# A change to a kernel

A Trainium2 kernel in raw Bass. Each change is traced through the code before it is run; then its result is given, and at the end why.

## The inputs

From the reference program:

~~~python
D_MODEL = 1024
BATCH = 1
SEQ = 256
DEPTH = 2
N_MEM = 256
HEAD_DIM = 64
ROPE_THETA = 500000.0
ROPE_FRACTION = 4
RMS_EPS = 1e-6
NEG_INF = -1e30
TINY = 1e-20
DSA_HEADS = 8
DSA_IDX_HEADS = 8
DSA_IDX_DIM = 32
DSA_TOPK = 256
DSA_QBLOCK = 128
MOBA_HEADS = 8
MOBA_BLOCK = 256
MOBA_TOPK = 3
MOBA_QBLOCK = 32
NSA_HEADS = 16
NSA_GROUPS = 4
NSA_CMP_LEN = 32
NSA_CMP_STRIDE = 16
NSA_SEL_LEN = 64
NSA_SEL_TOPK = 16
NSA_WINDOW = 512
NSA_QBLOCK = 32
NSA_FORCE = 1e4
MEM_HEADS = 4
MEM_HEAD_DIM = 128
D_FF = ((8 * D_MODEL + 3 * 256 - 1) // (3 * 256)) * 256
AB_SIZES = (DSA_HEADS * HEAD_DIM, HEAD_DIM, HEAD_DIM, DSA_IDX_HEADS * DSA_IDX_DIM, DSA_IDX_DIM, DSA_IDX_HEADS, MOBA_HEADS * HEAD_DIM, MOBA_HEADS * HEAD_DIM, MOBA_HEADS * HEAD_DIM)
AB_WIDTH = sum(AB_SIZES)
AB_MIX_WIDTH = (DSA_HEADS + MOBA_HEADS) * HEAD_DIM
C_SIZES = (NSA_HEADS * HEAD_DIM,) + (NSA_GROUPS * HEAD_DIM,) * 6 + (NSA_HEADS * 3,)
C_WIDTH = sum(C_SIZES)
C_MIX_WIDTH = NSA_HEADS * HEAD_DIM
def setup_inputs(seed=0):
    out = dict(first_inputs(seed))
    for name, value in second_inputs(seed + 1).items():
        if name != "x":
            out[name + "_2"] = value
    return out
def setup_inputs(seed=0):
    import zlib
    import numpy as np
    out = dict(_drawn_inputs(seed))
    spreads = {}
    factors = {'norm_mem': 8.0,
     'norm_mem_src': 7.384,
     'dsa_q_norm': 8.0,
     'dsa_k_norm': 8.0,
     'moba_q_norm': 8.0,
     'moba_k_norm': 8.0,
     'nsa_q_norm': 8.0,
     'nsa_kcmp_norm': 8.0,
     'nsa_ksel_norm': 8.0,
     'nsa_kwin_norm': 8.0,
     'nsa_cmp_pos_k': 7.731,
     'mem_q_norm': 8.0,
     'mem_k_norm': 8.0,
     'gm_ln_b_2': 20.39,
     'mla_q_norm_g_2': 8.0,
     'mla_kv_norm_g_2': 4.918,
     'hg_norm_g_2': 23.431,
     'ffn_norm_g_2': 3.654,
     'gm_ln_g_2': 8.0,
     'gm_b_s_2': 2.682,
     'ff_conv_b_2': 8.0}
    for name, (base, spread) in spreads.items():
        noise = np.random.default_rng([zlib.crc32(name.encode()), seed]).standard_normal(out[name].shape)
        drawn = base * np.exp(spread * noise) if base else spread * noise
        out[name] = jnp.asarray(drawn.astype(out[name].dtype))
    for name, factor in factors.items():
        out[name] = (out[name] * factor).astype(out[name].dtype)
    return out
~~~

## The kernel

This version passes the check below. Parts that the changes do not touch are left out, as marked.

~~~python
from contextlib import ExitStack
import numpy as np
import concourse.bass as bass
from concourse import mybir
F32 = mybir.dt.float32
I32 = mybir.dt.int32
ALU = mybir.AluOpType
ACT = mybir.ActivationFunctionType
AX_X = mybir.AxisListType.X
P = 128
TOK = 256
TT = TOK // P
D = 1024
# ... lines 14 to 17 left out
REMOVED = -3e38
# ... lines 19 to 199 left out
def build(nc, stream, adaw_d, crow_d, xin, memin, cols_d, rows_d, gmrows_d, gmws_d, cmpw_d, consts_d, pos_d, out_d):
    with ExitStack() as ctx:
# ... lines 202 to 218 left out
        att_s = sb("att_s", [P, 3, 3, 2])
# ... lines 220 to 230 left out
        def sem(name):
            if name not in sems:
                sems[name] = ctx.enter_context(nc.semaphore(name))
            return sems[name]
# ... lines 235 to 275 left out
        w1k, w1v = view(HID, CMP_LEN, HD), view(HID + 2048, CMP_LEN, HD)
        w2 = view(HID + 4096, 2, HD)
        h1 = view(HID + 4224, 2, NSA_GROUPS, N_CMP)
        kcmp_tm = view(HID + 4352, 2, HD)
        kcmpT = view(HID + 4480, NSA_GROUPS * N_CMP)
        vcmp = view(HID + 4544, NSA_GROUPS, HD)
        blk = view(PB, 2, 2, CMP_LEN, N_CMP)
        gm_v = view(TM, TT, GM_INNER)
        gm_u = view(HID, GM_INNER // P, TOK)
        gm_lng, gm_lnb = view(QT, GM_INNER), view(QT + 2048, GM_INNER)
        gm_bs = view(QT + 4096, GM_GROUPS, P)
        gm_ws = view(QT + 5120, GM_GROUPS, P)
        cqT, ckvT = view(HID, 2, TOK), view(HID + 512, TOK)
        krT = view(KWT, TOK)
        ybuf = view(TM, 4, TOK)
        hg_q, hg_k, hg_b, hg_e = (view(2048 * i, 8, TOK) for i in range(4))
        hg_Q, hg_K, hg_g = (view(2048 * i, 8, TOK) for i in range(4, 7))
        hg_e2 = view(20352, 8, TOK)
        hg_Q2, hg_K2 = view(22528, 8, TOK), view(24576, 8, TOK)
        hg_es, hg_Qs, hg_Ks = (hg_e, hg_e2), (hg_Q, hg_Q2), (hg_K, hg_K2)
        hg_v = view(2048 * 7, TT, 1024)
        hg_W, hg_T, hg_E = view(2048 * 6, 2, 4, DK // 2, P), view(20352, 4, DK // 2, P), view(22528, 2, 8, P)
        hg_a = view(2048 * 8, 3, HG_HEADS, P)
        HGB = (5, 6, 7, 4)
        hg_lb = view(2048 * 8 + 3584, 8, DK)
        hg_o, hg_o2 = view(2048 * 2, TT, 1024), view(2048 * 3, TT, 1024)
        HG_OB, HG_TB = (3, 2, 5, 6), (7, 4)
        units = []
        def add_units(tag, pairs, make):
            first = len(units)
            for pair in range(pairs):
                for qt in range(TT):
                    units.append(make(pair, qt))
            return first, len(units)
        def dsa_unit(pair, qt):
            nk = P * (qt + 1)
            return dict(qt=qt, nk=nk, scale=HD ** -0.5, mask=selmask[:, qt, 0:nk], gate=None, dv=HD,
                        s=[[(qT[HD * e:HD * e + HD, pair, qt * P:qt * P + P], kT[HD * e:HD * e + HD, 0, 0:nk])]
                           for e in range(2)],
                        v=[[tm[:, kt, AB_V:AB_V + HD] for kt in range(qt + 1)]] * 2,
                        out=oT[:, pair, qt * P:qt * P + P], add=False)
        def moba_unit(pair, qt):
            nk = P * (qt + 1)
            return dict(qt=qt, nk=nk, scale=HD ** -0.5, mask=causal[:, qt, 0:nk], gate=None, dv=HD,
                        s=[[(qT[HD * e:HD * e + HD, 4 + pair, qt * P:qt * P + P],
                             kT[HD * e:HD * e + HD, 1 + pair, 0:nk])] for e in range(2)],
                        v=[[tm[:, kt, AB_BV + HD * (2 * pair + e):AB_BV + HD * (2 * pair + e + 1)]
                            for kt in range(qt + 1)] for e in range(2)],
                        out=oT[:, 4 + pair, qt * P:qt * P + P], add=False)
        def nsa_units(kind):
            def make(pair, qt):
                g = pair // 2
                gate = [stat[:, 5 + qt, 3 * (2 * pair + e) + kind:3 * (2 * pair + e) + kind + 1] for e in range(2)]
                if kind == 0:
                    return dict(qt=qt, nk=N_CMP, scale=HD ** -0.5, mask=cmpmask[:, qt, 0:N_CMP], gate=gate, dv=HD,
                                s=[[(qT[HD * e:HD * e + HD, pair, qt * P:qt * P + P],
                                     kcmpT[HD * e:HD * e + HD, g * N_CMP:g * N_CMP + N_CMP])] for e in range(2)],
                                v=[[vcmp[0:N_CMP, g, :]]] * 2, out=oT[:, pair, qt * P:qt * P + P], add=False)
                nk = P * (qt + 1)
                keys, v0 = (kT, NS_VS) if kind == 1 else (kwT, NS_VW)
                return dict(qt=qt, nk=nk, scale=HD ** -0.5, mask=causal[:, qt, 0:nk], gate=gate, dv=HD,
                            s=[[(qrT[HD * e:HD * e + HD, pair, qt * P:qt * P + P],
                                 keys[HD * e:HD * e + HD, g, 0:nk])] for e in range(2)],
                            v=[[tm[:, kt, v0 + HD * g:v0 + HD * g + HD] for kt in range(qt + 1)]] * 2,
                            out=oT[:, pair, qt * P:qt * P + P], add=True)
            return make
        def mem_unit(pair, qt):
            return dict(qt=qt, nk=TOK, scale=MEM_DIM ** -0.5, mask=None, gate=None, dv=MEM_DIM,
                        s=[[(qT[:, 2 * pair + e, qt * P:qt * P + P], kT[:, 2 * pair + e, :])] for e in range(2)],
                        v=[[tm[:, kt, 512 + MEM_DIM * (2 * pair + e):512 + MEM_DIM * (2 * pair + e + 1)]
                            for kt in range(TT)] for e in range(2)],
                        out=oT[:, 2 * pair:2 * pair + 2, qt * P:qt * P + P], add=False)
        def mla_unit(pair, qt):
            nk = P * (qt + 1)
            s = []
            for e in range(2):
                hd = 2 * pair + e
                s.append([(qT[:, hd, qt * P:qt * P + P], kT[:, hd, 0:nk]),
                          (qrT[HD * e:HD * e + HD, pair, qt * P:qt * P + P], krT[HD * e:HD * e + HD, 0:nk])])
            return dict(qt=qt, nk=nk, scale=192 ** -0.5, mask=causal[:, qt, 0:nk], gate=None, dv=P, s=s,
# ... lines 356 to 361 stand in the diff
        U_NSA = [add_units("nsa", 8, nsa_units(kind)) for kind in range(3)]
        U_MEM1 = add_units("mem1", 2, mem_unit)
        U_MLA = add_units("mla", 4, mla_unit)
        def pair_jobs(c0, n, dst, d0):
            out = []
            for i in range(0, n, 2):
                m = min(2, n - i)
                out.append(dict(srcs=[tm[:, t, c0 + P * (i + j):c0 + P * (i + j + 1)] for j in range(m)
                                      for t in range(TT)], dst=dst[:, d0 + i:d0 + i + m, :]))
            return out
        turn_sets, n_turn = {}, [0]
        def add_turns(name, jobs):
            turn_sets[name] = (n_turn[0], jobs)
            n_turn[0] += len(jobs)
        dupk = view(HID + 1600, TT, 2 * HD)
        dupi = view(HID + 1856, TT, 4 * IDX_DIM)
        dupn = view(OT, TT, 8, 2 * HD)
        dupr = view(HID + 768, TT, 2 * HD)
        add_turns("idx", [dict(srcs=[tm[:, t, AB_IQ + P * j:AB_IQ + P * j + P] for j in range(2) for t in range(TT)],
                               dst=qrT[:, 0:2, :]),
                          dict(srcs=[dupi[:, t, :] for t in range(TT)], dst=qrT[:, 2:3, :])])
        add_turns("ab0", pair_jobs(AB_Q, 4, qT, 0) + [dict(srcs=[dupk[:, t, :] for t in range(TT)], dst=kT[:, 0:1, :])])
        add_turns("ab1", pair_jobs(AB_BQ, 4, qT, 4))
        add_turns("ab2", pair_jobs(AB_BK, 4, kT, 1))
        for i in range(2):
            add_turns(f"memk{i}", pair_jobs(0, 4, kT, 0))
            add_turns(f"memq{i}", pair_jobs(1024, 4, qT, 0))
            if i == 0:
                add_turns("nsa_c", pair_jobs(NS_KC, 4, qrT, 0))
                add_turns("nsa_q", pair_jobs(NS_Q, 8, qT, 0))
                add_turns("nsa_k", [dict(srcs=[dupn[:, t, g + j, :] for j in range(2) for t in range(TT)],
                                         dst=(kT if g < 4 else kwT)[:, g % 4:g % 4 + 2, :]) for g in range(0, 8, 2)])
                add_turns("nsa_qr", pair_jobs(NS_Q, 8, qrT, 0))
        add_turns("mla_q", pair_jobs(0, 2, view(HID, 3, TOK), 0))
        add_turns("mla_kv", [dict(srcs=[tm[:, t, 256:384] for t in range(TT)], dst=view(HID, 3, TOK)[:, 2:3, :])])
        add_turns("mla_kr", [dict(srcs=[dupr[:, t, :] for t in range(TT)], dst=krT.unsqueeze(1))])
        add_turns("mla_qr", pair_jobs(512, 4, qrT, 0))
        NORMS = {}
        for name in (["mix0", "mem", "mem0", "ffn0", "mix1", "mem1", "ffn1"]
                     + [f"{n}2_{i}" for i in range(LAYERS2) for n in ("mix", "ffn")] + ["final"]):
            NORMS[name] = len(NORMS)
        H_DONE, n_h = {}, 0
        for name in NORMS:
            if name != "mem":
                H_DONE[name] = n_h
                n_h += TT * DK
        SHIFTED = {}
        for i in range(LAYERS2):
            for n in ("mix", "ffn"):
                SHIFTED[f"{n}2_{i}"] = len(SHIFTED)
        WHOLE = ("mix0", "mem")
        ROOTS, SQUARES, ADDED, TAILS = {}, {}, {}, {}
        n_root = n_square = n_added = n_tail = 0
        for name in NORMS:
            ROOTS[name], SQUARES[name], ADDED[name], TAILS[name] = n_root, n_square, n_added, n_tail
            n_root += 1 if name in WHOLE else TT
            n_square += DK if name in WHOLE else DK + TAIL
            n_added += 0 if name in WHOLE else DK - TAIL - 1 + TT
            n_tail += 0 if name in WHOLE else TAIL
        SOURCE = {"mem0": "ab_out", "ffn0": "memo0", "mix1": "down0", "mem1": "nsa_out", "ffn1": "memo1",
                  "mix2_0": "down1", "final": f"cdown{LAYERS2 - 1}"}
        for i in range(LAYERS2):
            SOURCE[f"ffn2_{i}"] = (f"gm_out{i}", "mla_o", "hg_o")[i % 3]
            if i:
                SOURCE[f"mix2_{i}"] = f"cdown{i - 1}"
        HALF_FREED = {}
        for name, source in SOURCE.items():
            lin = PLAN[source]
            for n in range(TAIL):
                HALF_FREED[FREER[lin.g0 + lin.groups - TAIL + n][1]] = TAILS[name] + n + 1
        MOVING_SUMS, n_sums = {}, 0
        for lin in PLAN.values():
            if lin.kind == "V":
                MOVING_SUMS[lin.name] = n_sums
                n_sums += 1
            if lin.kind == "S" and not lin.name.startswith("gm_u") and lin.name != "hg_q":
                MOVING_SUMS[lin.name] = n_sums
                n_sums += len(lin.ktiles)
        DOWN_GROUP = [lin.g0 + p + 1 for lin in PLAN.values() if lin.kind == "S" and not lin.grows
                      for p in range(len(lin.pairs))]
# ... lines 442 to 533 left out
        def _(pe):
# ... lines 535 to 826 left out
            def projection_ahead(name, last_unit, early, late):
# ... lines 828 to 830 left out
                def more(count):
                    for n, k in steps[done[0]:done[0] + count]:
                        if done[0] == 0:
                            pe.wait_ge(sem("scores_read"), last_unit)
# ... lines 835 to 844 left out
            def attention(first, last_unit, between=None, operands=None, behind=None, drain=None):
                if behind is None:
                    behind = 1 if between is None else 0
                def scores(u):
                    un = units[u]
                    if operands is not None:
                        operands(u)
                    if u >= 2:
                        pe.wait_ge(sem("scores_read"), u - 1)
                    for e in range(2):
                        parts = un["s"][e]
                        for i, (q, k) in enumerate(parts):
                            ins = mm(spair[u % 2][:, e, 0:un["nk"]], q, k, i == 0, i == len(parts) - 1)
                    ins.then_inc(sem("scores_done"), 1)
                def turn_p(u):
                    un = units[u]
                    nk = un["nk"]
# ... lines 862 to 865 left out
                    if nk < P:
                        for e in range(2):
                            ins = mm(tb[0:nk, e * TOK:e * TOK + P], pb[:, u % 3, e, 0:nk], ident, True, True)
                    else:
                        for e in range(2):
                            for kt in range(nk // P):
# ... lines 872 to 874 left out
                def values(u):
                    un = units[u]
                    kp = min(un["nk"], P)
# ... lines 878 to 883 left out
                    for e in range(2):
                        vs = un["v"][e]
                        out = ob[HD * e:HD * e + HD, 0:P] if un["dv"] == HD else ob[:, e * P:e * P + P]
# ... lines 887 to 1171 left out
                for r in range(RING):
                    sp.wait_ge(sem("slab_used"), n * RING + (r + 1))
                    sp.dma_start(ring[:, r * SLAB * P:(r + 1) * SLAB * P],
                                 stream[bass.ds(n * RING + (RING + r), 1)].rearrange("a p n -> (a p) n")
                                 ).then_inc(sem(f"slab_in{r}"), 16)
            for d in range(whole, SLABS):
                sp.wait_ge(sem("slab_used"), d - RING + 1)
                r = d % RING
                sp.dma_start(ring[:, r * SLAB * P:(r + 1) * SLAB * P], stream[d]).then_inc(sem(f"slab_in{r}"), 16)
            quarter = DK // 2
            for n in range(2 * TT):
                ks, ts = slice(n % 2 * quarter, n % 2 * quarter + quarter), HALVES[n // 2]
                sp.wait_ge(sem("out_ready"), n + 1)
                sp.dma_start(out_d[:, ks, ts], h[:, ks, ts]).then_inc(sem("out_done"), 16)
            sp.wait_ge(sem("out_done"), 32 * TT)
        @block.scalar
        def _(act):
            seq = [0]
            def link(ins):
                seq[0] += 1
                ins.then_inc(sem("act_chain"), 1)
                act.wait_ge(sem("act_chain"), seq[0])
            def root(name, cols, i):
                act.wait_ge(sem("sum_done"), ROOTS[name] + i + 1)
                if ROOTS[name]:
                    act.wait_ge(sem("rstd_read"), ROOTS[name])
                nc.scalar.activation(rstd[:, 0, cols], banks[SUMB][:, cols], ACT.Sqrt, bias=EPS_COL,
                                     scale=1.0 / D).then_inc(sem("root_done"), 1)
            def whole_squares(name, src, dst):
                if name == "mem":
                    act.wait_ge(sem("mem_in"), 16)
                if name == "mix0":
                    act.wait_ge(sem("x_in"), 16)
                for k in range(DK):
                    if name == "mix0" and k == DK // 2:
                        act.wait_ge(sem("x_in2"), 16)
                    nc.scalar.activation(dst[:, k, :], src[:, k, :], ACT.Square).then_inc(sem("sq_done"), 1)
                root(name, slice(0, TOK), 0)
            def first_copy(g, e):
                act.wait_ge(sem("mm_done"), g + 1)
                nc.scalar.copy(e[:, 7, :], banks[USED[g][0]][:, 0:P]).then_inc(sem("first_copied"), 1)
            def squares(name, shift=None, ebuf=None):
                lin = PLAN[SOURCE[name]]
                late = lin.g0 + lin.groups - DK
                for k in range(DK - TAIL):
                    g = lin.g0 + (k // 2 if lin.kind == "S" else k)
                    if lin.kind == "S" and k % 2 == 0:
                        first_copy(g, ebuf[:, k // 2 % 2])
                    act.wait_ge(sem("freed_dve"), FREER[g][1])
                    nc.scalar.activation(h[:, k, :], x[:, k, :], ACT.Square).then_inc(sem("sq_done"), 1)
                for i in range(TT):
                    for n in range(TAIL):
                        k = DK - TAIL + n
                        if i == 0:
                            act.wait_ge(sem("x_half"), TAILS[name] + n + 1)
                        else:
                            act.wait_ge(sem("freed_dve"), FREER[late + k][1])
                        nc.scalar.activation(h[:, k, HALVES[i]], x[:, k, HALVES[i]], ACT.Square
                                             ).then_inc(sem("sq_done"), 1)
                    root(name, HALVES[i], i)
                    for k in range(DK if shift is not None else 0):
                        act.wait_ge(sem("h_scaled"), DK * (TT * SHIFTED[name] + i) + k + 1)
                        nc.scalar.activation(h[:, k, HALVES[i]], h[:, k, HALVES[i]], ACT.Identity,
                                             bias=shift[:, k:k + 1]).then_inc(sem("h_done"), 1)
            def turn_copies(name):
                first, jobs = turn_sets[name]
                for j, job in enumerate(jobs, first):
                    act.wait_ge(sem("turned"), j + 1)
                    n = len(job["srcs"])
                    nc.scalar.copy(job["dst"], banks[TB[j % 2]][:, 0:n * P].rearrange("p (a t) -> p a t", t=TOK)
                                   ).then_inc(sem("turn_copied"), 1)
            def memory_out(i, n):
                lin = PLAN[f"memk{i}" if n < 2 else f"memva{i}"]
                g, c, w = lin.g0 + n % 2, 512 * (n // 2), lin.N * P
                act.wait_ge(sem("mm_done"), g + 1)
                nc.scalar.copy(tm[:, n % 2, c:c + w], banks[SPARE][:, 0:w]).then_inc(sem("freed_act"), 1)
            def attention(first, last_unit, between=None):
                def probs(u):
                    un = units[u]
                    act.wait_ge(sem("max_done"), u + 1)
# ... lines 1252 to 1257 stand in the diff
                    un = units[u]
                    nk = un["nk"]
                    act.wait_ge(sem("pT_done"), u + 1)
                    if u >= 2:
                        act.wait_ge(sem("o_done"), u - 1)
                    tb = banks[TB[0 if between is not None else u % 2]]
                    if nk == TOK:
                        ins = nc.scalar.copy(pT[:, u % 2, :, :].rearrange("p a q -> p (a q)"), tb[:, :])
                    else:
                        kp = min(nk, P)
                        ins = nc.scalar.copy(pT[0:kp, u % 2, 0:4:2, :],
                                             tb[0:kp, :].rearrange("p (a q) -> p a q", a=4)[:, 0:4:2, :])
                    ins.then_inc(sem("pT_copied"), 1)
                for i in range(first, last_unit + 2):
                    if i < last_unit:
                        probs(i)
                    if i - 2 >= first:
                        copy_p(i - 2)
                    if between is not None:
                        between(i - first)
            def roots(before, value, src, n, scale, after):
                act.wait_ge(sem(before), value)
                nc.scalar.activation(src, src, ACT.Sqrt, bias=EPS_COL[0:n], scale=scale).then_inc(sem(after), 1)
            def gates(name, ebuf):
                lin = PLAN[name]
                act.wait_ge(sem("mm_done"), lin.g0 + 1)
                nc.scalar.activation(hid[:, 0, :], banks[USED[lin.g0][0]][:, 0:TOK], ACT.Silu
                                     ).then_inc(sem("freed_act"), 1)
                for t in range(1, FT):
                    first_copy(lin.g0 + 1 + t, ebuf[:, t % 2])
                    act.wait_ge(sem("freed_dve"), FREER[lin.g0 + 1 + t][1])
                    nc.scalar.activation(hid[:, t, :], ebuf[:, t % 2, 0:2, :].rearrange("p a q -> p (a q)"), ACT.Silu
                                         ).then_inc(sem("gated"), 1)
            def conv(i):
                lin = PLAN[f"cup{i}"]
                paired = {ns[0]: g for ns, _, g in lin.pairs}
                tapped = sum(len(PLAN[f"cup{j}"].pairs) for j in range(i))
                def first_tap(t, w):
                    n = t + FT * w
                    if t >= 2:
                        act.wait_ge(sem("hid_done" if w else "conv_gate"), FT * i + t - 1)
                    if t in paired:
                        act.wait_ge(sem("freed_dve"), FREER[paired[t]][1])
                        e = list(paired).index(t) % 2
                        source = high[:, e, 2 * w:2 * w + 2, :].rearrange("p a q -> p (a q)")
                    else:
                        act.wait_ge(sem("mm_done"), lin.at[n] + 1)
                        source = banks[USED[lin.at[n]][0]][:, 0:TOK]
                    nc.scalar.activation(ybuf[:, (2 * t + w) % 4, :], source, ACT.Identity,
                                         bias=col(f"conv_b{i}", n), scale=col(f"conv_w{i}", 2 * 2 * FT + n)
                                         ).then_inc(sem("conv_first"), 1)
                def gate(t):
                    if t in paired:
                        act.wait_ge(sem("pair_tapped"), 2 * (tapped + list(paired).index(t)) + 1)
                    else:
                        act.wait_ge(sem("freed_dve"), FREER[lin.at[t]][1])
                    nc.scalar.activation(hid[:, t, :], ybuf[:, 2 * t % 4, :], ACT.Silu).then_inc(sem("conv_gate"), 1)
                for t in range(FT + 1):
                    if t in paired:
                        first_copy(paired[t], high[:, list(paired).index(t) % 2])
                    if t >= 1:
                        gate(t - 1)
                    if t < FT:
                        first_tap(t, 0)
                        first_tap(t, 1)
            EPS_COL = stat[:, 0, 0:1]
            def memory_root(i):
                roots("memk_sums", i + 1, stat[:, 1, 0:TT * MEM_HEADS], P, 1.0 / MEM_DIM, "memk_root")
            def memory(i, norm):
                for t in range(TT):
                    roots("memq_sums", TT * i + t + 1, stat[:, 2, t * MEM_HEADS:(t + 1) * MEM_HEADS], P,
                          1.0 / MEM_DIM, "memq_root")
                turn_copies(f"memq{i}")
                attention(*(U_MEM0, U_MEM1)[i])
                squares(norm)
            def body():
                act.wait_ge(sem("eps_done"), 1)
                nc.scalar.activation(stat[:, 0, 1:2], EPS_COL, ACT.Square)
                whole_squares("mix0", x, h)
                whole_squares("mem", memT, mT)
# ... lines 1338 to 1408 left out
                for i in range(LAYERS2):
                    if i % 3 == 0:
# ... lines 1411 to 1413 left out
                        for t in range(TT):
                            act.wait_ge(sem("mm_done"), lin.g0 + t + 1)
                            nc.scalar.activation(gm_v[:, t, 0:512], banks[USED[lin.g0 + t][0]][:, :], gelu,
                                                 accum_out=stat[:, 3, 4 * t:4 * t + 1]).then_inc(sem("freed_act"), 1)
                        for u, (_, g) in enumerate(lin.panels):
# ... lines 1419 to 1421 left out
                            for t in range(TT):
                                at = 4 * t + u + 1
                                nc.scalar.activation(
                                    gm_v[:, t, 512 * (u + 1):512 * (u + 2)].rearrange("p (a q) -> p a q", a=2),
                                    wide[:, t:4:2, :], gelu, accum_out=stat[:, 3, at:at + 1]).then_inc(sem("gm_gelu"), 1)
                        def deviations(t):
                            if t == 0:
                                act.wait_ge(sem("gm_mean"), 1 + n3)
                            for c in range(2):
# ... lines 1431 to 1433 left out
                                nc.scalar.activation(gm_junk[c], gm_v[:, t, 1024 * c:1024 * c + 1024], ACT.Square,
                                                     bias=stat[:, 4, 2 + t:3 + t], accum_out=stat[:, 3, at:at + 1]
# ... lines 1436 to 1493 left out
                    else:
# ... lines 1495 to 1532 left out
                        for q4 in range(2):
# ... lines 1534 to 1540 left out
                            nc.scalar.activation(r, r, ACT.Sqrt, bias=EPS_COL, scale=1.0 / P).then_inc(sem("hg_root"), 1)
# ... lines 1542 to 1551 left out
        def _(dve):
# ... lines 1553 to 1707 left out
            def moving_sums(src, dst, j, w):
                b = src[:, 2 * j:2 * (j + w), :].rearrange("p (j a) t -> p j a t", a=2)
                b11, b12, b21, b22 = (b[:, :, a, HALVES[i]] for a in range(2) for i in range(TT))
                t1, t2, t3, t4 = (dst[:, i, j:j + w, :] for i in range(4))
                V.tensor_tensor(t3, b22, b12, ALU.subtract)
                link(V.tensor_tensor(t1, b12, b11, ALU.subtract))
                link(V.tensor_tensor(t2, b22, t1, ALU.subtract))
                V.tensor_tensor(t4, b21, t2, ALU.subtract).then_inc(sem("moving_summed"), 1)
            def combined_first(g, e):
                dve.wait_ge(sem("first_copied"), FIRST[g])
                one = banks[USED[g][0]].rearrange("p (s q) -> p s q", q=P)
                return chained(V.tensor_tensor(e[:, 0:5:4, :], one[:, 1:3, :], e[:, 7:8, :].broadcast_to([P, 2, P]),
                                               ALU.add))
            def combined_second(g, e, first):
                after(first)
                two = banks[USED[g][1]].rearrange("p (s q) -> p s q", q=P)
                return chained(V.tensor_tensor(e[:, 5:7, :], two[:, 0:2, :], e[:, 4:5, :].broadcast_to([P, 2, P]),
                                               ALU.add))
            def combined_last(g, e, second):
                after(second)
                two = banks[USED[g][1]].rearrange("p (s q) -> p s q", q=P)
                V.tensor_tensor(e[:, 3, :], two[:, 0, :], e[:, 6, :], ALU.add)
                return V.tensor_tensor(e[:, 1:3, :], two[:, 2:4, :], e[:, 5:7, :], ALU.add)
            def combined(g, e):
                dve.wait_ge(sem("first_copied"), FIRST[g])
                one, two = (banks[b].rearrange("p (s q) -> p s q", q=P) for b in USED[g])
                link(V.tensor_tensor(e[:, 0:5:4, :], one[:, 1:3, :], e[:, 7:8, :].broadcast_to([P, 2, P]), ALU.add))
                link(V.tensor_tensor(e[:, 5:7, :], two[:, 0:2, :], e[:, 4:5, :].broadcast_to([P, 2, P]), ALU.add))
                V.tensor_tensor(e[:, 3, :], two[:, 0, :], e[:, 6, :], ALU.add)
                return V.tensor_tensor(e[:, 1:3, :], two[:, 2:4, :], e[:, 5:7, :], ALU.add)
            def evacuate(name, dst, after=None):
                lin = PLAN[name]
                for n in range(lin.groups):
                    g = lin.g0 + n
                    dve.wait_ge(sem("mm_done"), g + 1)
                    if lin.kind == "T":
                        w = min(4, lin.N - n // 2 * 4) * P
                        V.tensor_copy(dst(n % 2, n // 2 * 512, w), banks[g % 2][:, 0:w]).then_inc(sem("freed_dve"), 1)
                    else:
                        V.tensor_copy(dst(n), banks[g % 2][:, 0:TOK]).then_inc(sem("freed_dve"), 1)
                    if after is not None:
                        after(n)
            def head_sums(name, src, heads, dim, sq, sums, signal):
                lin = PLAN[name]
                dve.wait_ge(sem("freed_dve"), FREER[lin.g0 + lin.groups - 1][1])
                link(V.tensor_tensor(sq, src, src, ALU.mult))
                V.tensor_reduce(sums, sq.rearrange("p t (h d) -> p t h d", d=dim), AX_X, ALU.add
                                ).then_inc(sem(signal), 1)
            def head_scale(src, heads, dim, sums, root, value, gain):
                dve.wait_ge(sem(root), value)
                link(V.reciprocal(sums, sums))
                v = src.rearrange("p t (h d) -> p t h d", d=dim)
                for t in range(TT):
                    link(V.tensor_tensor(v[:, t], v[:, t],
                                         sums[:, t * heads:(t + 1) * heads].unsqueeze(2).broadcast_to([P, heads, dim]),
                                         ALU.mult))
                link(V.tensor_tensor(src, src, gain, ALU.mult))
            def rotate(src, heads, dim, rot, f0, tmp):
                for t in range(TT):
                    rotate_at(t, src[:, t, :], heads, dim, rot, f0, tmp)
            def rotate_at(t, src, heads, dim, rot, f0, tmp):
                half = rot // 2
                v = src.rearrange("p (h d) -> p h d", d=dim)
                a, b = v[:, :, 0:half], v[:, :, half:rot]
                c = rope[:, 0, t, f0:f0 + half].unsqueeze(1).broadcast_to([P, heads, half])
                s = rope[:, 1, t, f0:f0 + half].unsqueeze(1).broadcast_to([P, heads, half])
                n = heads * half
                w = [tmp[:, i * n:(i + 1) * n].rearrange("p (h d) -> p h d", d=half) for i in range(4)]
                V.tensor_tensor(w[0], a, c, ALU.mult)
                V.tensor_tensor(w[1], b, s, ALU.mult)
                V.tensor_tensor(w[2], b, c, ALU.mult)
                link(V.tensor_tensor(w[3], a, s, ALU.mult))
                V.tensor_tensor(a, w[0], w[1], ALU.subtract)
                link(V.tensor_tensor(b, w[2], w[3], ALU.add))
            def attention(first, last_unit, between=None):
                def maxima(u):
                    un = units[u]
                    nk = un["nk"]
                    s = spair[u % 2][:, :, 0:nk]
                    p = pb[:, u % 3, :, 0:nk]
# ... lines 1788 to 1793 stand in the diff
                        ins = V.scalar_tensor_tensor(p, s, un["scale"],
                                                     un["mask"].unsqueeze(1).broadcast_to([P, 2, nk]),
                                                     ALU.mult, ALU.add)
                    ins.then_inc(sem("scores_read"), 1)
                    dve.wait_ge(sem("scores_read"), u + 1)
                    V.tensor_reduce(att_s[:, u % 3, 0, :], p, AX_X, ALU.max, negate=True).then_inc(sem("max_done"), 1)
                def weights(u):
                    un = units[u]
                    dve.wait_ge(sem("exp_done"), u + 1)
                    r = att_s[:, u % 3, 2, :]
                    link(V.reciprocal(r, att_s[:, u % 3, 1, :]))
                    for e in range(2):
                        p = pb[:, u % 3, e, 0:un["nk"]]
                        if un["gate"] is None:
                            ins = V.tensor_scalar(p, p, r[:, e:e + 1], None, ALU.mult)
                        else:
                            ins = V.tensor_scalar(p, p, r[:, e:e + 1], un["gate"][e], ALU.mult, ALU.mult)
                    ins.then_inc(sem("p_done"), 1)
                def outputs(u):
                    un = units[u]
                    dve.wait_ge(sem("o_done"), u + 1)
                    ob = banks[OB[u % 2]]
                    src = ob[:, 0:P] if un["dv"] == HD else ob[:, 0:TOK].rearrange("p (e q) -> p e q", e=2)
                    if un["add"]:
                        dve.wait_ge(sem("o_read"), u + 1 - 2 * TT * NSA_GROUPS)
                        ins = V.tensor_tensor(un["out"], src, un["out"], ALU.add)
                    else:
                        ins = V.tensor_copy(un["out"], src)
                    ins.then_inc(sem("o_read"), 1)
                for i in range(first, last_unit + 4):
                    if i < last_unit:
                        maxima(i)
                    if first <= i - 1 < last_unit:
                        weights(i - 1)
                    if i - 4 >= first:
                        outputs(i - 4)
                    if between is not None:
                        between(i - first)
            def up_tiles(i, early=None):
                lin = PLAN[f"up{i}"]
                ebuf = (low, high)[i]
                dve.wait_ge(sem("h_done"), H_DONE[f"ffn{i}"] + TT * DK)
                moving_sums(h, upT[i], 0, DK // 2)
                up_weights()
                dve.wait_ge(sem("mm_done"), lin.g0 + 2)
                dve.wait_ge(sem("freed_act"), FREER[lin.g0][1])
                V.tensor_tensor(hid[:, 0, :], banks[USED[lin.g0 + 1][0]][:, 0:TOK], hid[:, 0, :], ALU.mult
                                ).then_inc(sem("freed_dve"), 1)
                ada_tile()
                def gated(t):
                    dve.wait_ge(sem("gated"), (FT - 1) * i + t)
                    V.tensor_tensor(hid[:, t, :], ebuf[:, t % 2, 2:4, :].rearrange("p a q -> p (a q)"), hid[:, t, :],
                                    ALU.mult).then_inc(sem("hid_up"), 1)
                    j, w = lin_down[t]
                    if w:
                        dve.wait_ge(sem("hid_up"), (FT - 1) * i + t)
                        dve.wait_ge(sem("freed_dve"), FREER[lin.g0 + 1][1])
                        moving_sums(hid, downT, j, w)
                lin_down = [(0, 0)] * FT
                for j, w in PLAN[f"down{i}"].ktiles:
                    lin_down[2 * (j + w) - 1] = (j, w)
                for t in range(1, FT):
                    if t == 3 and early is not None:
                        early()
                    g, e, q = lin.g0 + 1 + t, ebuf[:, t % 2], None
                    first = combined_first(g, e)
                    if t + 2 < FT:
                        q = next_pair()
                        base, own = UP_PAIRS[q][0], up_own(q)
                        weight_sum(base, DK // 2, own, 2)
                    second = combined_second(g, e, first)
                    if q is not None:
                        total = chained(weight_sum(base, DK // 2, own, 0))
                    combined_last(g, e, second).then_inc(sem("freed_dve"), 1)
                    if q is not None:
                        after(total)
                        less = chained(weight_sum(base, DK // 2, own, 1))
                    if t >= 2:
                        gated(t - 1)
                    if q is not None:
# ... lines 1874 to 1957 left out
            def ada_tile():
# ... lines 1959 to 1965 left out
                V.tensor_tensor_reduce(out=w, in0=w, in1=crow[:, :], scale=1.0, scalar=col(f"ada_b{i}", t),
                                       op0=ALU.mult, op1=ALU.add, accum_out=mod[:, i, t:t + 1]
# ... lines 1968 to 2001 left out
            def memory(i, out):
# ... lines 2003 to 2023 left out
                V.engine_nop().then_inc(sem("rows_used1" if i == 0 else "rows_used3"), 1)
# ... lines 2025 to 2031 left out
            def body():
# ... lines 2033 to 2109 left out
                def queries_keys(i):
# ... lines 2111 to 2117 left out
                    else:
                        ins = V.engine_nop()
# ... lines 2120 to 2127 left out
                def index_scores(b):
# ... lines 2129 to 2140 left out
                    V.engine_nop().then_inc(sem("idx_read"), 1)
                def panels(group):
# ... lines 2143 to 2156 left out
                    if group == 7:
                        queries_keys(2)
                        V.engine_nop().then_inc(sem("rows_used0"), 1)
# ... lines 2160 to 2165 left out
                def top_round(i):
# ... lines 2167 to 2175 left out
                    if i == TOPK // 8 - 1:
                        link(V.tensor_scalar(selmask, score, -2e38, 2 * NEG, ALU.is_gt, ALU.mult))
# ... lines 2178 to 2185 left out
                V.engine_nop().then_inc(sem("hid_free"), 1)
# ... lines 2187 to 2224 left out
                def panels(group):
# ... lines 2226 to 2236 left out
                    if group == 7:
                        link(query_parts(2))
                        V.engine_nop().then_inc(sem("rows_used2"), 1)
                        rotated_keys()
                    if group == 8:
# ... lines 2242 to 2246 left out
                        V.engine_nop().then_inc(sem("nsa_q_rope"), 1)
# ... lines 2248 to 2250 left out
                V.engine_nop().then_inc(sem("nsa_gate_in"), 1)
# ... lines 2252 to 2257 left out
                V.engine_nop().then_inc(sem("gm_free"), 1)
# ... lines 2259 to 2265 left out
                for i in range(LAYERS2):
# ... lines 2267 to 2363 left out
                    elif i % 3 == 1:
# ... lines 2365 to 2393 left out
                        V.engine_nop().then_inc(sem("mla_rope"), 1)
                        attention(*U_MLA)
                        residual("mla_o", f"ffn2_{i}", gain, gate)
                    else:
# ... lines 2398 to 2455 left out
                        def decayed(lv):
                            if lv < 2:
                                dve.wait_ge(sem("hg_zero"), lv + 1)
                            if lv == 8:
                                V.engine_nop().then_inc(sem("hg_QK"), 1)
# ... lines 2461 to 2469 left out
                        def placed(lv):
                            n = hg_first[lv]
                            for b in ([2] if lv == 0 else [0, 1]):
                                for q4 in range(2):
# ... lines 2474 to 2480 left out
                                    else:
                                        mask = levels[:, lv - 1, :].bitcast(I32).unsqueeze(1).broadcast_to([P, 4, P])
                                        ins = V.copy_predicated(a4, mask, s4)
# ... lines 2484 to 2540 left out
                    if i == 2:
                        V.engine_nop().then_inc(sem("gm_free"), 1)
# ... lines 2543 to 2666 left out
~~~

## The check

Each version is built for the chip and then run in the instruction-level simulator with its race detector on. The run must end, and the outputs must be finite and agree with the reference within bounds. A version can fail by a data race, a semaphore race, a deadlock, NaN or inf, wrong values, a read of memory that it has not written, or a refusal by the build. The simulator fills memory that was never written with NaN and refuses most reads of bytes that still belong to an earlier tile.

## Change 1, to the kernel above

~~~diff
--- before.py
+++ after.py
@@ -356,6 +356,8 @@
                         v=[[tm[:, kt, 1024 + P * (2 * pair + e):1024 + P * (2 * pair + e + 1)]
                             for kt in range(qt + 1)] for e in range(2)],
                         out=oT[:, 2 * pair:2 * pair + 2, qt * P:qt * P + P], add=False)
+        def fused(un):
+            return un["mask"] is not None and un["nk"] == TOK
         U_MOBA = add_units("moba", 4, moba_unit)
         U_DSA = add_units("dsa", 4, dsa_unit)
         U_MEM0 = add_units("mem0", 2, mem_unit)
@@ -1252,6 +1254,7 @@
                     for e in range(2):
                         p = pb[:, u % 3, e, 0:un["nk"]]
                         ins = nc.scalar.activation(p, p, ACT.Exp, bias=att_s[:, u % 3, 0, e:e + 1],
+                                                   scale=-1.0 if fused(un) else 1.0,
                                                    accum_out=att_s[:, u % 3, 1, e:e + 1])
                     ins.then_inc(sem("exp_done"), 1)
                 def copy_p(u):
@@ -1788,6 +1791,14 @@
                     dve.wait_ge(sem("scores_done"), u + 1)
                     if u >= 3:
                         dve.wait_ge(sem("pT_done"), u - 2)
+                    if fused(un):
+                        for e in range(2):
+                            ins = V.tensor_tensor_reduce(out=p[:, e, :], in0=s[:, e, :], in1=un["mask"],
+                                                         scale=-un["scale"], scalar=-3e38, op0=ALU.add, op1=ALU.min,
+                                                         accum_out=att_s[:, u % 3, 0, e:e + 1])
+                        ins.then_inc(sem("scores_read"), 1)
+                        V.engine_nop().then_inc(sem("max_done"), 1)
+                        return
                     if un["mask"] is None:
                         ins = V.tensor_scalar(p, s, un["scale"], None, ALU.mult)
                     else:
~~~

### Trace

1. Hunks in order.
 - Build level: `fused(un)` is true when a mask exists and `nk == TOK` (256).
 - ScalarE `probs`: the Exp takes `scale=-1.0` for fused units; it reads `pb[:, u % 3, e]` and `att_s[:, u % 3, 0, e]`, and accumulates into `att_s[:, u % 3, 1, e]`.
 - VectorE `maxima`: for fused units, two `tensor_tensor_reduce` calls read `spair[u % 2]` (PSUM) and the mask, and write `pb` and `att_s[..., 0, e]`. Then `scores_read` +1, an `engine_nop` with `max_done` +1, and `return`.

2. Which units are fused? `moba_unit` has `nk = P * (qt + 1)`: u=0 (qt=0) gives 128, not fused; u=1 (qt=1) gives 256, fused. DSA, MLA and NSA kinds 1 and 2 alternate in the same way. NSA kind 0 has `nk=N_CMP`; `vcmp[0:N_CMP, g, :]` indexes partitions, so it is at most 128 and not fused. Memory units have `mask=None`. Both engines apply the same predicate, so no unit gets the sign of one path and the scale of the other.

3. Semaphore counts. The old path gives `scores_read` +1 and `max_done` +1 per unit. The new one gives +1 on the e=1 reduce and +1 on the nop, then returns before the old tail. After u=1 both stand at 2, after the last unit at the same totals as before. PE's `scores_read >= u - 1` still opens. No hang follows from the counts.

4. Removed wait: `dve.wait_ge(sem("scores_read"), u + 1)` is skipped on the fused path. It guarded VectorE's own read of `p` by `tensor_reduce`; that read is gone too. The two reduces touch different halves, e=0 and e=1, so neither reads the other's output.

5. Is `max_done` tied to completion of the reduces? ScalarE waits only on it. The increment sits on an `engine_nop`, and the Trainium skill's VectorE page says an `ENGINE_NOP` does reach the engine, unlike a sequencer-only `NOP`; the PSUM page calls VectorE's queue strict FIFO. The nop therefore follows both reduces on the datapath. The skill does not say outright that the nop's increment waits for the previous write to land, so a small race risk stays open here.

6. Slot reuse: `pb[u % 3]` is still guarded by `pT_done >= u - 2` above the new branch. For `att_s` slot u % 3, `weights(u-3)` was issued on VectorE earlier and had waited on `exp_done >= u - 2`, so the Exp that read the old bias is done.

7. Operands. in0 is `s[:, e, :]`, [128, 256] in PSUM; in1 is the mask in SBUF, [128, 256]; one PSUM input only. The output is `p[:, e, :]` in SBUF, the accumulator one column. The same instruction form is already used in `ada_tile`. Legal as far as the printed lines show.

8. Arithmetic of the elementwise part. `out = (s + mask) * -scale`, so p holds the negated scaled scores. Exp with `scale=-1.0` restores the sign. The mask is multiplied by 0.125, but a magnitude near 1e30 still kills the position. The minimum of p is the negated maximum, the right bias. The sign scheme closes.

9. What is `scalar=-3e38`? `ada_tile` passes `scalar=col(f"ada_b{i}", t)` with `op1=ALU.add` and `accum_out=mod[...]`: the ada bias enters the sum, so `scalar` is the initial value of the reduction. For `op1=ALU.min` the start is then -3e38.

10. Run u=1, e=0. p on the diagonal is an ordinary number and at masked positions large and positive. min(-3e38, p) is -3e38 for every row. So `att_s[:, 1, 0, 0]` = -3e38 in all partitions.

11. Follow it on. Exp computes exp(-p - 3e38), an argument hugely negative for every key, so every exponential is 0 and `accum_out` is 0. `weights(1)` does `V.reciprocal(r, att_s[:, 1, 1, :])`: 1/0 = inf. Then `V.tensor_scalar(p, p, r[:, e:e + 1], None, ALU.mult)` forms 0 * inf = NaN. NaN goes through `pT` into `oT` and the residual.

12. Weighing. Counts, slots and operands close; the nop's signal is a possible race only. The start value of the minimum fails on every schedule at the first fused unit, with an infinite reciprocal and then NaN. The forecast is a non-finite value, with a race at the nop as the distant second.

Verdict before the run: it produces NaN or inf (chance of passing: 4 in 100).

### Result

The version produced NaN or inf.

~~~text
NonfiniteError: att_s has 128 nonfinite elements, 100%
~~~

## Trying a fix

Steps 9 to 11 found this fault. The 128 nonfinite elements of `att_s`, 100%, fit one [128, 1] column, likely the infinite `r[:, e:e + 1]` that `weights` reads. The added `scalar=-3e38` must be a start above every p. No other printed reduction has this slip.

~~~diff
--- before.py
+++ after.py
@@ -1795,5 +1795,5 @@
                         for e in range(2):
                             ins = V.tensor_tensor_reduce(out=p[:, e, :], in0=s[:, e, :], in1=un["mask"],
-                                                         scale=-un["scale"], scalar=-3e38, op0=ALU.add, op1=ALU.min,
+                                                         scale=-un["scale"], scalar=3e38, op0=ALU.add, op1=ALU.min,
                                                          accum_out=att_s[:, u % 3, 0, e:e + 1])
                         ins.then_inc(sem("scores_read"), 1)
~~~

With a start of 3e38 the minimum is the smallest negated score, so the Exp argument is the score minus its row maximum, one exponential is 1 and the reciprocal stays finite. No count or space changes. The first fault may have hidden a race on `att_s` or `p` at the `engine_nop` that raises `max_done`; the kernel signals through such nops elsewhere, so a pass is much likelier. Chance of passing: 88 in 100.

The patched version passed the check.

The run confirms that the change passes once the start value is 3e38; the patched version was not run on a chip. The patch cures the fault, since the true row minimum now reaches `accum_out`. It gives up nothing: the fused reduce, the dropped wait and the nop's `max_done` all stay. The forecast's possible race at that `engine_nop` did not show in the checker. No other printed place needs mending.

## Why change 1 failed

Where a running reduction is to give the result of its elements alone, its start value must leave that result unchanged; for `ALU.min` that means no lower than the true minimum. In `ada_tile` the start is the bias, which is meant to enter the sum. That `scalar` is the start comes from the code's use of it in `ada_tile`. Before the change `V.tensor_reduce` took the maximum with no seed given. A chip would be harmed too: the Trainium skill's ScalarE page gives func(scale * in + bias), and the zero sum follows from arithmetic; this was not run on one.

The trace in hindsight. The forecast was right, and steps 9 to 11 decided it. One figure in step 8 is too narrow: 0.125 is `HD ** -0.5`, but the MLA units, fused too, use `192 ** -0.5`, about 0.072, which changes nothing in the argument. Recounted: unit 1 has `nk` 256 and is the first fused unit; both counters stand at 2 after it. The message stops at `att_s`, so the NaN from 0 * inf that step 11 adds downstream is not shown. Step 7 rested on `ada_tile` for legality, and the build did accept the instruction. The doubt of step 5, whether the nop's `max_done` follows the reduces' writes, is settled for the checker: the patched version keeps that nop and shows no race. For a chip it stays open, as that was not run.

To carry over. When a separate reduction is fused into an instruction that takes a start value, check that the seed cannot change the result under the new operator, unless it is meant to enter it: when negated scores turn a maximum into a minimum, a very low seed must become a very high one.
